# A change to a kernel

A Trainium2 kernel in Tile. Each change is traced through the code before it is run; then its result is given, and at the end why.

## The inputs

From the reference program:

~~~python
D_MODEL = 1024
BATCH = 1
SEQ = 512
DEPTH = 1
DEC_BATCH = 8
DEC_SEQ = 1
PAST_LEN = 1024
PAGE_SIZE = 128
A_HEADS = 4
A_HEAD_DIM = 64
A_QK_DIM = 2 * A_HEAD_DIM
A_V_DIM = 2 * A_HEAD_DIM
A_WIDTH = A_HEADS * A_V_DIM
R_HEAD = 64
R_HEADS = 8
R_WIDTH = R_HEADS * R_HEAD
R_LORA_W = 64
R_LORA_A = 64
R_LORA_G = 128
R_SHIFT_W = 3 * R_WIDTH + R_LORA_W + R_LORA_A + R_LORA_G
D_FF = -(-8 * D_MODEL // (3 * 256)) * 256
OFF_Q = 0
OFF_K = OFF_Q + A_HEADS * A_QK_DIM
OFF_V = OFF_K + A_HEADS * A_QK_DIM
OFF_R = OFF_V + A_WIDTH
OFF_G = OFF_R + R_SHIFT_W
IN_WIDTH = OFF_G + 2 * D_MODEL
Q_BLOCK = 128
NORM_EPS = 1e-6
GN_EPS = 64e-5
kernel_name = "griffin_diffattn_rwkv7_swiglu_step"
_first_inputs = setup_inputs
_narrow_inputs = setup_inputs
~~~

The reference program's inputs, by name, type and shape:

~~~text
x_prompt: float32 [1, 512, 1024]
x_sample: float32 [8, 1, 1024]
cache_k: float32 [1, 80, 128, 4, 128]
cache_v: float32 [1, 80, 128, 4, 128]
page_table: int32 [8, 8]
state_wkv: float32 [1, 8, 8, 64, 64]
state_shift: float32 [1, 8, 1792]
norm_mix: float32 [1, 1024]
w_in: float32 [1, 1024, 5376]
q_gain: float32 [1, 64]
k_gain: float32 [1, 64]
lambda_q1: float32 [1, 64]
lambda_k1: float32 [1, 64]
lambda_q2: float32 [1, 64]
lambda_k2: float32 [1, 64]
attn_out_gain: float32 [1, 128]
w_pa: float32 [1, 512, 1024]
shift_mu: float32 [1, 1792]
w0: float32 [1, 512]
w2: float32 [1, 64, 512]
a0: float32 [1, 512]
a2: float32 [1, 64, 512]
g2: float32 [1, 128, 512]
k_k: float32 [1, 512]
k_a: float32 [1, 512]
r_k: float32 [1, 8, 64]
gn_w: float32 [1, 512]
gn_b: float32 [1, 512]
w_pb: float32 [1, 512, 1024]
w_out: float32 [1, 1024, 1024]
norm_ffn: float32 [1, 1024]
w_gate: float32 [1, 1024, 2816]
w_up: float32 [1, 1024, 2816]
w_down: float32 [1, 2816, 1024]
~~~

## The kernel

This version passes the check below. Parts that the changes do not touch are left out, as marked.

~~~python
import math
from contextlib import ExitStack
import numpy as np
import concourse.bass as bass
import concourse.tile as tile
from concourse import mybir
F32 = mybir.dt.float32
F32R = mybir.dt.float32r
I32 = mybir.dt.int32
AF = mybir.ActivationFunctionType
ALU = mybir.AluOpType
AX = mybir.AxisListType
PSUM = bass.MemoryType.PSUM
DRAM = bass.MemoryType.DRAM
D = 1024
T = 520
TP = 512
# ... lines 18 to 25 left out
NPOOL = 80
# ... lines 27 to 30 left out
NEG = -1.0e30
# ... lines 32 to 41 left out
CC = {"eps": 0, "gneps": 1, "ln256": 2, "slope": 3, "nslope": 4, "c0": 5, "c1": 6}
# ... lines 43 to 46 left out
def host_consts():
    f = np.float32
    p = np.arange(128)
    c = {}
    c["ident"] = np.eye(128, dtype=f)
    c["ones"] = np.ones((128, 128), f)
    c["blk"] = (p[:, None] // 64 == p[None, :] // 64).astype(f)
    s, t = p[:, None], p[None, :]
    same = s // C == t // C
    excl = (same & (s < t)).astype(f)
    incl = (same & (s <= t)).astype(f)
    tri = np.stack([excl.reshape(128, 4, C), incl.reshape(128, 4, C)], axis=2)
    c["tri"] = np.ascontiguousarray(tri.reshape(128, 256))
    r, q, r2 = p % 32, np.arange(64) // 32, np.arange(64) % 32
# ... lines 61 to 75 stand in the diff
    sv = (pb[:, None, None] == np.arange(8)[None, None, :]) & (ph[:, None, None] == np.arange(4)[None, :, None])
    c["selv"] = sv.astype(f).reshape(128, 32)
    cc = np.zeros((128, NCC), f)
    cc[:, 0] = EPS
    cc[:, 1] = GN_EPS
    cc[:, 2] = 8 * math.log(2.0)
    hh = (p // 2) % 4
    cc[:, 3] = np.array(SLOPE)[hh]
    cc[:, 4] = -np.array(SLOPE)[hh]
    cc[:, 5] = (p % 2 == 0)
# ... lines 86 to 97 stand in the diff
        'snq': 2076,
        'solve': 1848,
        'srwkv': 1570,
        'ak': 3233,
        'snew': 1650,
        'V0': 616,
        'V1': 626,
        'V2': 636,
# ... lines 106 to 119 left out
 'W': {'gate0': 'p',
# ... lines 121 to 133 left out
       'gate8': 'p',
       'gate9': 'p',
       'k': 'd',
       'lora': 'd',
       'prep0': 'p',
       'prep1': 'p',
       'prep2': 'p',
       'prep3': 'p',
# ... lines 142 to 148 stand in the diff
 'raw': 2,
# ... lines 150 to 156 stand in the diff
 'SC': 1}
def body(ctx, tc, A):
    nc = tc.nc
    act, dve, pool, pe, sp = nc.scalar, nc.vector, nc.gpsimd, nc.tensor, nc.sync
    cst = ctx.enter_context(tc.tile_pool(name="cst", bufs=1))
    wp = ctx.enter_context(tc.tile_pool(name="wp", bufs=2))
    xp = ctx.enter_context(tc.tile_pool(name="xp", bufs=1))
    dp = ctx.enter_context(tc.tile_pool(name="dp", bufs=1, space=DRAM))
    p1 = ExitStack()
    psp = p1.enter_context(tc.tile_pool(name="psp", bufs=1, space=PSUM))
    c1 = p1.enter_context(tc.tile_pool(name="c1", bufs=1))
    wk = p1.enter_context(tc.tile_pool(name="wk", bufs=1))
    wload_eng = [dve]
    def Q4(st, name):
        return wk.tile([128, 1040], F32, tag="Q4", bufs=BUFS["Q4"], name=name)
    def T2(st, name, dt=F32):
        return wk.tile([128, T], dt, tag="T2" + st, bufs=BUFS["T2" + st], name=name)
    def SM(st, name, shape, bufs=2):
        return wk.tile(list(shape), F32, tag="sm" + st + name, bufs=bufs, name=name)
    def PS(st):
        return psp.tile([128, 512], F32, tag="S" + st, bufs=BUFS["S" + st], name="ps" + st)
    def PS32(st):
        return PS(st)[:, :32].rearrange("p (h b) -> p h b", h=4)
    def dram(name, shape):
        return dp.tile(shape, F32, name=name)
    gd = dram("gd", [128, 32, 32])
    bkd = dram("bkd", [8, 128, 512])
    vtd = dram("vtd", [512, 512])
    wrd = dram("wrd", [8, 128, 4, 128])
    bvd = dram("bvd", [128, 4, 520])
    td = dram("td", [128, 32, 32])
# ... lines 188 to 194 stand in the diff
        a = A[name]
        t = pool_.tile([rows] + list(a.shape[1:]), F32, name="c_" + name)
        sp.dma_start(out=t, in_=a)
        return t
    def tload(st, name, rows=128):
        t = T2(st, "c_" + name)[0:rows, :TP]
        sp.dma_start(out=t, in_=A[name])
        return t
    with tc.high_priority():
        PVT = load(cst, "pv")
        CCT = load(cst, "cc")
        ONES = load(cst, "ones")
    RSTD = cst.tile([128, T], F32, name="RSTD")
# ... lines 208 to 212 left out
    def bc(ap, n):
        return ap.unsqueeze(2).to_broadcast([ap.shape[0], ap.shape[1], n])
    def wload(src, ncol):
        eng = wload_eng[0]
        with tc.high_priority():
            raw = wp.tile([128, 1024], F32, tag="raw", bufs=BUFS["raw"], name="raw")
            sp.dma_start(out=raw[:, :ncol], in_=src)
            r = []
            for o in range(0, ncol, 512):
                n = min(512, ncol - o)
                hi = wp.tile([128, 512], F32R, tag="whi", bufs=BUFS["w"], name="whi")
                act.copy(out=hi[:, :n], in_=raw[:, o:o + n])
                lo = wp.tile([128, 512], F32R, tag="wlo", bufs=BUFS["w"], name="wlo")
                eng.tensor_tensor(out=lo[:, :n], in0=raw[:, o:o + n], in1=hi.bitcast(F32)[:, :n], op=ALU.subtract)
                r += [(hi[:, i:i + 128], lo[:, i:i + 128]) for i in range(0, n, 128)]
        return r
    HALF = [slice(0, HF), slice(HF, T)]
    def dense_half(ps, wts, xhl, c, first=True, last=True):
        n = len(wts)
        for k in range(n):
            whi, wlo = wts[k]
            xhi, xlo = xhl[k]
# ... lines 235 to 237 left out
    first = list(PLAN["FIRST"])
    def PD():
        if first:
            return PS(first.pop(0))[:, :HF]
        return psp.tile([128, 512], F32, tag="D", bufs=BUFS["D"], name="psD")[:, :HF]
    def dense(wts, xhl, evac):
        for c in HALF:
            ps = PD()
            dense_half(ps, wts, xhl, c)
            with tc.high_priority():
                evac(ps, c)
    def split(src, hi, lo, scale=None):
        if scale is None:
            act.copy(out=hi, in_=src)
            dve.tensor_tensor(out=lo, in0=src, in1=hi.bitcast(F32), op=ALU.subtract)
        else:
            act.activation(out=hi, in_=src, func=AF.Copy, scale=scale)
            dve.scalar_tensor_tensor(out=lo, in0=src, scalar=scale, in1=hi.bitcast(F32), op0=ALU.mult, op1=ALU.subtract)
# ... lines 256 to 268 left out
    def rsq(out, t, in_, n, eps):
        if eps is None:
            lut(out=out, in_=in_, func=AF.Ln, scale=65536.0)
            lut(out=out, in_=out, func=AF.Exp, scale=-0.5, bias=cc("ln256")[0:out.shape[0]])
        else:
            lut(out=out, in_=in_, func=AF.Ln, scale=1.0 / n, bias=cc(eps)[0:out.shape[0]])
            lut(out=out, in_=out, func=AF.Exp, scale=-0.5)
# ... lines 276 to 278 left out
        else:
            dve.scalar_tensor_tensor(out=t, in0=in_, scalar=float(n * EPSV[eps]), in1=t, op0=ALU.add, op1=ALU.mult)
        dve.scalar_tensor_tensor(out=out, in0=t, scalar=-3.0 * n, in1=out, op0=ALU.add, op1=ALU.mult)
# ... lines 282 to 285 left out
    X = xp.tile([128, 8, 2 * T], F32R, tag="X", name="X")
    XHI, XLO = X[:, :, :T], X[:, :, T:]
    xhl = [(XHI[:, k, :], XLO[:, k, :]) for k in range(8)]
    early = {}
    def x_stage():
# ... lines 291 to 294 left out
        for k in range(8):
# ... lines 296 to 298 left out
            if k == PLAN["PRE"]:
                early[24] = wload(A["w_in"][24], 1024)
# ... lines 301 to 303 left out
            if k:
                dve.tensor_tensor(out=xa, in0=xa, in1=sq, op=ALU.add)
        for c in HALF:
            ps = PS("A")[:, :HF]
            pe.matmul(out=ps, lhsT=ONES, rhs=xa[:, c], start=True, stop=True)
            rsq(RSTD[:, c], T2("A", "rt")[:, :HF], ps, D, "eps")
    x_stage()
    BLK = load(c1, "blk")
    IDENT = load(c1, "ident")
# ... lines 313 to 337 left out
    def lora():
# ... lines 339 to 352 left out
        ps = PS("R")
        pe.matmul(out=ps[0:8, :], lhsT=th[0:65, TP:T], rhs=W2A, start=True, stop=True)
        lut(out=sgs[0:8, :TP], in_=ps[0:8, :], func=AF.Sigmoid)
        for hp in range(4):
# ... lines 357 to 360 left out
        ps = PS32("R")
        for hp in range(4):
# ... lines 363 to 369 left out
    DT = c1.tile([128, 16, 4], F32, name="DT")
# ... lines 371 to 375 left out
    def prep(hp):
        tiles = []
# ... lines 378 to 385 left out
        for q in range(2):
# ... lines 387 to 390 left out
            lut(out=e, in_=ps.rearrange("p g x -> p (g x)"), func=AF.Exp, scale=-CDEC)
            lut(out=e3[:, q * 256:(q + 1) * 256].rearrange("p (c t) -> p c t", t=C),
                in_=ps.rearrange("p g (c i t) -> p (g c) i t", c=4, i=2)[:, :, 1, :], func=AF.Exp, scale=CDEC)
            e = e.rearrange("p (c i t) -> p c i t", i=2, t=C)
            act.copy(out=DT[:, 8 * q:8 * q + 8, hp], in_=e[:, :, 1, C - 1])
            e12.append(e)
        inv, nt = T2("R", "kinv")[:, :TP], T2("R", "knt")[:, :TP]
        act.activation(out=nt, in_=kv, func=AF.Square, scale=pv("k_k", hp))
        ps = PS("R")
# ... lines 400 to 407 left out
        dve.tensor_scalar(out=kp, in0=a, scalar1=pv("k_a", hp), scalar2=OKA[:, hp:hp + 1], op0=ALU.mult, op1=ALU.add)
# ... lines 409 to 423 left out
        for h2 in range(2):
            r0, h = 64 * h2, 2 * hp + h2
            ps = PS("R").rearrange("p (a c) -> p a c", a=8)
            for p in range(8):
                for e in range(2):
                    c = slice(64 * e, 64 * e + 64)
                    pe.matmul(out=ps[c, PI(p), :], lhsT=bkp[p // 4][r0:r0 + 64, p % 4, c], rhs=arp[p // 4][r0:r0 + 64, p % 4, c],
                              start=True, stop=True)
            dve.tensor_tensor(out=G[:, h], in0=ps, in1=MASKG.unsqueeze(1).to_broadcast([128, 8, 64]), op=ALU.mult)
            for e in range(2):
                act.dma_start(out=gd.rearrange("(e p h) s t -> e h s p t", e=2, h=8)[e, h], in_=G[64 * e:64 * e + 32, h, :, 0:32])
        yield
        ac = T2("R", "ac")[:, :TP]
        for q in range(2):
            pool.tensor_tensor(out=bks[q], in0=bks[q], in1=bc(DT[:, 8 * q:8 * q + 8, hp], 64), op=ALU.mult)
            act.dma_start(out=wrd[4 * q:4 * q + 4, :, hp, :].rearrange("a p c -> p a c"), in_=arp[q])
            act.copy(out=ac[:, q * 256:(q + 1) * 256].rearrange("p (c t) -> p c t", t=C), in_=ars[q][:, :, 0, :])
        ps = PS("R")
        for g in range(4):
            pe.transpose(out=ps[:, g * 128:(g + 1) * 128], in_=ac[:, g * 128:(g + 1) * 128], identity=IDENT)
        act.copy(out=AT[:, :, hp * 128:(hp + 1) * 128], in_=ps.rearrange("p (g c) -> p g c", g=4))
        for q in range(2):
            ps = PS("R")
            for i in range(4):
                pe.transpose(out=ps[:, i * 128:(i + 1) * 128], in_=bkp[q][:, i, :], identity=IDENT)
            t = T2("R", "bst")[:, :TP]
            act.copy(out=t, in_=ps)
            act.dma_start(out=bkd[4 * q:4 * q + 4, :, hp * 128:(hp + 1) * 128].rearrange("a p c -> p a c"),
                          in_=t.rearrange("p (a c) -> p a c", a=4))
        ps = PS("R")
        for g in range(4):
            pe.transpose(out=ps[:, g * 128:(g + 1) * 128], in_=vv[:, g * 128:(g + 1) * 128], identity=IDENT)
        t = T2("R", "vst")[:, :TP]
        act.copy(out=t, in_=ps)
        act.dma_start(out=vtd[:, hp * 128:(hp + 1) * 128].rearrange("(a p) c -> p a c", p=128), in_=t.rearrange("p (a c) -> p a c", a=4))
        dve.scalar_tensor_tensor(out=kp, in0=rv, scalar=pv("r_k", hp), in1=kp, op0=ALU.mult, op1=ALU.mult)
        ps = PS("R")
# ... lines 461 to 463 left out
    SV = c1.tile([128, 5, 64], F32, name="SV")
    SVV = c1.tile([128, 32], F32, name="SVV")
    def sample_vec():
        kS, rS, vS = KRV[:, 0], KRV[:, 1], KRV[:, 2]
        vec = SM("R", "vec", [128, 4, 5, NB], 1)
        def s32(name):
            return SM("R", name, [128, 4, NB], 1)
        kks, ksq = s32("kks"), s32("ksq")
        dve.tensor_tensor(out=kks, in0=kS, in1=bc(pv("k_k", 0, 4), NB), op=ALU.mult)
        act.activation(out=ksq, in_=kks, func=AF.Square)
        ps = PS32("R")
# ... lines 475 to 481 left out
        dve.tensor_tensor(out=kks, in0=aS, in1=bc(pv("k_a", 0, 4), NB), op=ALU.mult)
        dve.tensor_tensor(out=kks, in0=kks, in1=bc(OKA, NB), op=ALU.add)
# ... lines 484 to 486 left out
        dve.tensor_tensor(out=ksq, in0=rS, in1=bc(pv("r_k", 0, 4), NB), op=ALU.mult)
        dve.tensor_tensor(out=ksq, in0=ksq, in1=vec[:, :, 2, :], op=ALU.mult)
        ps = PS32("R")
# ... lines 490 to 493 left out
        ps = PS("R")
        for hp in range(4):
            pe.transpose(out=ps[0:40, hp * 128:(hp + 1) * 128], in_=vec[:, hp, :, :], identity=IDENT)
        svt = T2("R", "svt")
        act.copy(out=svt[0:40, :TP], in_=ps[0:40, :])
        act.dma_start(out=sd, in_=svt[0:40, :TP])
        sdv = sd.rearrange("(v b) (h j) -> (b h) v j", b=8, j=64)
        sdi = sd.rearrange("(v b) (h i j) -> v i (b h) j", b=8, i=2, j=32)
        for i in range(2):
# ... lines 503 to 511 stand in the diff
        rr = Q4("R", "rr")[:, :1024]
        pool.memset(rr, 0.0)
        pool.memset(rr[:, 0:1024:33], 1.0)
        rr = rr.rearrange("p (s t) -> p s t", t=C)
        tmpr = Q4("R", "tmpr")
        for s in range(C - 1):
            n, m = s + 1, C - 1 - s
            tv = tmpr[:, :n * m].rearrange("p (a b) -> p a b", b=m)
            dve.tensor_tensor(out=tv, in0=rr[:, 0:n, s:s + 1].to_broadcast([128, n, m]),
                              in1=au[:, s:s + 1, s + 1:C].to_broadcast([128, n, m]), op=ALU.mult)
            dve.tensor_tensor(out=rr[:, 0:n, s + 1:C], in0=rr[:, 0:n, s + 1:C], in1=tv, op=ALU.add)
        act.dma_start(out=td, in_=rr)
        for e in range(2):
            for pp in range(2):
                r0 = 32 * (2 * pp + e)
                u0 = 64 * e + 32 * pp
                act.dma_start(out=TT[r0:r0 + 32].rearrange("s g h t -> s (g h) t"), in_=td[u0:u0 + 32].rearrange("u s t -> s u t"))
    YBN = []
    GNW = scaled("gn_w", 4, -1.0 / 128)
    def gnorm(y, rows, c0):
        yv = y[0:rows, :TP].rearrange("p (h i) -> p h i", i=64)
        mean = SM("R", "gmean", [128, 8])
        dve.tensor_reduce(out=mean[0:rows], in_=yv, axis=AX.X, op=ALU.add)
        act.mul(out=mean[0:rows], in_=mean[0:rows], mul=1.0 / 64)
        dve.tensor_tensor(out=yv, in0=yv, in1=bc(mean[0:rows], 64), op=ALU.subtract)
        sq = wk.tile([128, TP], F32, tag="gsq", bufs=1, name="gsq")[0:rows]
        act.activation(out=sq, in_=y[0:rows, :TP], func=AF.Square)
        var = SM("R", "gvar", [128, 8])
        dve.tensor_reduce(out=var[0:rows], in_=sq.rearrange("p (h i) -> p h i", i=64), axis=AX.X, op=ALU.add)
        rs, nt = SM("R", "grs", [128, 8]), SM("R", "gnt", [128, 8])
        rsq(rs[0:rows], nt[0:rows], var[0:rows], 64.0, "gneps")
        dve.tensor_tensor(out=yv, in0=yv, in1=bc(rs[0:rows], 64), op=ALU.mult)
        ps = PS("R")
        for hp in range(4):
            pe.transpose(out=ps[:, hp * 128:hp * 128 + rows], in_=y[0:rows, hp * 128:(hp + 1) * 128], identity=IDENT[0:rows, 0:rows])
        for hp in range(4):
            dve.tensor_scalar(out=YBN[hp][:, c0:c0 + rows], in0=ps[:, hp * 128:hp * 128 + rows], scalar1=GNW[:, hp:hp + 1],
                              scalar2=pv("gn_b", hp), op0=ALU.mult, op1=ALU.add)
    def sample_rwkv():
        sa, ysr = SM("R", "sa", [128, 32], 1), SM("R", "ysr", [128, 32], 1)
        def vb(i):
            return SV[:, i:i + 1, :].to_broadcast([128, 8, 64])
        for q in range(4):
            c = slice(8 * q, 8 * q + 8)
            S = T2("R", "S")[:, :TP].rearrange("p (i j) -> p i j", j=64)
            tmp = T2("R", "Stmp")[:, :TP].rearrange("p (i j) -> p i j", j=64)
            act.dma_start(out=S, in_=A["wkv"][:, c, :])
            pool.tensor_tensor(out=tmp, in0=S, in1=vb(0), op=ALU.mult)
            dve.tensor_reduce(out=sa[:, c], in_=tmp, axis=AX.X, op=ALU.add)
            pool.tensor_tensor(out=S, in0=S, in1=vb(4), op=ALU.mult)
            pool.tensor_tensor(out=tmp, in0=bc(sa[:, c], 64), in1=vb(1), op=ALU.mult)
            pool.tensor_tensor(out=S, in0=S, in1=tmp, op=ALU.add)
            pool.tensor_tensor(out=tmp, in0=bc(SVV[:, c], 64), in1=vb(2), op=ALU.mult)
            pool.tensor_tensor(out=S, in0=S, in1=tmp, op=ALU.add)
            act.dma_start(out=A["o_wkvs"][:, c, :], in_=S)
            pool.tensor_tensor(out=tmp, in0=S, in1=vb(3), op=ALU.mult)
            dve.tensor_reduce(out=ysr[:, c], in_=tmp, axis=AX.X, op=ALU.add)
        act.dma_start(out=yd, in_=ysr)
        ys = wk.tile([128, TP], F32, tag="yg", bufs=2, name="ys")
# ... lines 571 to 574 left out
    st = {}
    def scan_ak(g):
        uvs = []
        ps = PS("R")
        for pp in range(2):
# ... lines 580 to 582 left out
            for e in range(2):
                k = slice(64 * e + 32, 64 * e + 64)
                act.dma_start(out=uv[k, :TP], in_=vtd[p * 64 + e * 32:p * 64 + e * 32 + 32, :])
            for h in range(8):
                for e in range(2):
                    k, o = slice(64 * e + 32, 64 * e + 64), 32 * (2 * pp + e)
                    pe.matmul(out=ps[o:o + 32, h * 64:h * 64 + 64], lhsT=G[k, h, PI(p), 0:32], rhs=uv[k, h * 64:h * 64 + 64],
                              start=True, stop=True)
        ak = T2("R", "ak")[:, :TP]
        act.copy(out=ak, in_=ps)
        return ak, uvs
    def scan_u0(g, ak):
        ps = PS("R")
        for h in range(8):
            for cc4 in range(4):
                k = slice(32 * cc4, 32 * cc4 + 32)
                pe.matmul(out=ps[k, h * 64:h * 64 + 64], lhsT=TT[k, g, h, :], rhs=ak[k, h * 64:h * 64 + 64], start=True, stop=True)
        u0 = T2("R", "u0")[:, :TP]
        act.copy(out=u0, in_=ps)
        return u0
    def scan_w(p):
        g, pp = p // 2, p % 2
        bt = T2("R", "bt")
        act.dma_start(out=bt[:, :TP], in_=bkd[p])
        wr = T2("R", "wr")[:, :TP].rearrange("p (h e i t) -> p h e i t", h=4, e=2, i=2)
        act.dma_start(out=wr.rearrange("p h e i t -> p h (e i t)"), in_=wrd[p])
        for e in range(2):
            k = slice(32 * (2 * pp + e), 32 * (2 * pp + e) + 32)
            ps = PS("R")[:, :128].rearrange("p (h x) -> p h x", h=4)
            for h in range(8):
                o = 64 * (h % 2)
                pe.matmul(out=ps[o:o + 64, h // 2, :], lhsT=AT[k, g, h * 64:h * 64 + 64], rhs=TT[k, g, h, :], start=True, stop=True)
            act.copy(out=wr[:, :, e, 0, :], in_=ps)
        return bt, wr
    def scan_chain(p, bt, wr, uv, u0):
        pp = p % 2
        b0 = 64 * pp
        if pp == 0:
            st["y"] = wk.tile([128, TP], F32, tag="yg", bufs=2, name="yg")
        yg = st["y"]
        for e in range(2):
            c = 2 * p + e
            r0, w0 = 64 * e, 32 * (2 * pp + e)
# ... lines 626 to 634 stand in the diff
                dve.tensor_copy(out=uv[r0:r0 + 32, :TP], in_=u0[w0:w0 + 32, :])
                pool.memset(yg[0:32, :], 0.0)
            ps = PS("C")[:, :256].rearrange("p (h x) -> p h x", h=4)
            for h in range(8):
                j0 = 64 * (h % 2)
# ... lines 640 to 657 stand in the diff
        yg = st["y"]
        ps = PS("R")
        for h in range(8):
            for e in range(2):
                k, o = slice(64 * e, 64 * e + 64), b0 + 32 * e
                pe.matmul(out=ps[o:o + 32, h * 64:h * 64 + 64], lhsT=G[k, h, PI(p), 32:64], rhs=uv[k, h * 64:h * 64 + 64],
                          start=True, stop=True)
        yr = yg[b0:b0 + 64, :TP]
        dve.tensor_tensor(out=yr, in0=ps[b0:b0 + 64, :], in1=yr, op=ALU.add)
# ... lines 667 to 675 stand in the diff
    def qk_proj(lst, n0, h, gain, xs, nm):
        x = T2("A", nm)
        lst.append(x)
        proj(n0 + h, x)
        pool.tensor_copy(out=xs[:, h, :], in_=x[:, TP:])
        y, t = T2("A", "qsq")[:, :TP], T2("A", "qnt")[:, :TP]
        act.activation(out=t, in_=x[:, :TP], func=AF.Square)
        ps = PS("A")
# ... lines 684 to 686 left out
    def qk_norm_s(x, gain):
        y, t = SM("A", "s32", [128, 4, NB]), SM("A", "t32", [128, 4, NB])
        act.activation(out=t, in_=x, func=AF.Square)
        ps = PS32("A")
# ... lines 691 to 694 left out
    GQ = c1.tile([128, 4], F32, name="GQ")
# ... lines 696 to 702 left out
    CF = c1.tile([128, 2], F32, name="CF")
    CFS = c1.tile([128, 1], F32, name="CFS")
    GO = c1.tile([128, 1], F32, name="GO")
    def lam():
        LV = T2("A", "lamv")[:, :256].rearrange("p (a b c) -> p a b c", a=2, b=2)
        act.dma_start(out=LV, in_=A["lamv"])
        lp = SM("A", "lp", [128, 2, 64], 1)
        dve.tensor_tensor(out=lp, in0=LV[:, :, 0, :], in1=LV[:, :, 1, :], op=ALU.mult)
        ls = SM("A", "ls", [128, 2], 1)
        dve.tensor_reduce(out=ls, in_=lp, axis=AX.X, op=ALU.add)
        lut(out=ls, in_=ls, func=AF.Exp)
        dve.tensor_tensor(out=CF[:, 1:2], in0=ls[:, 1:2], in1=ls[:, 0:1], op=ALU.subtract)
        dve.tensor_scalar(out=CF[:, 1:2], in0=CF[:, 1:2], scalar1=-LAM0, scalar2=None, op0=ALU.add)
        dve.memset(CF[:, 0:1], 1.0)
        dve.scalar_tensor_tensor(out=CFS, in0=cc("c1"), scalar=CF[:, 1:2], in1=cc("c0"), op0=ALU.mult, op1=ALU.add)
# ... lines 718 to 725 left out
    def v_proj(h):
# ... lines 727 to 729 left out
        ps = PS("A")
        for kb in range(4):
            pe.transpose(out=ps[:, kb * 128:(kb + 1) * 128], in_=vh[:, kb * 128:(kb + 1) * 128], identity=IDENT)
        VT.append(T2("A", "VT")[:, :TP])
        act.copy(out=VT[h], in_=ps)
        ps = PS("A")
        pe.transpose(out=ps[0:8, 0:128], in_=vh[:, TP:], identity=IDENT)
        act.copy(out=vs[:, h * 128:(h + 1) * 128], in_=ps[0:8, 0:128])
    def attn(h):
        ot = T2("A", "ot")[:, :TP]
        for qt in range(4):
            n = 128 * (qt + 1)
            mx = SM("A", "mx", [128, 2])
            zz = SM("A", "zz", [128, 2])
            es = []
            for c in range(2):
                ps = PS("A")
# ... lines 747 to 749 left out
                dve.tensor_tensor_reduce(out=e[:, :n], in0=ps[:, :n], in1=st["abase"][:, 512 - n:512], scale=1.0, scalar=-3.0e38,
                                         op0=ALU.add, op1=ALU.max, accum_out=mx[:, c:c + 1])
                es.append(e)
            nb = SM("A", "nb", [128, 2])
            act.mul(out=nb, in_=mx, mul=-SLOPE[h])
            for c in range(2):
                lut(out=es[c][:, :n], in_=es[c][:, :n], func=AF.Exp, scale=SLOPE[h], bias=nb[:, c:c + 1],
                               accum_out=zz[:, c:c + 1])
            dve.reciprocal(out=zz, in_=zz)
            dve.tensor_tensor(out=zz, in0=zz, in1=CF, op=ALU.mult)
            act.activation(out=es[0][:, :n], in_=es[0][:, :n], func=AF.Copy, scale=zz[:, 0:1])
            dve.scalar_tensor_tensor(out=es[0][:, :n], in0=es[1][:, :n], scalar=zz[:, 1:2], in1=es[0][:, :n], op0=ALU.mult, op1=ALU.add)
            ps = PS("A")
            for kb in range(qt + 1):
                pe.transpose(out=ps[:, kb * 128:(kb + 1) * 128], in_=es[0][:, kb * 128:(kb + 1) * 128], identity=IDENT)
            act.copy(out=es[1][:, :n], in_=ps[:, :n])
            ps = PS("A")
            for kb in range(qt + 1):
                pe.matmul(out=ps[:, :128], lhsT=VT[h][:, kb * 128:(kb + 1) * 128], rhs=es[1][:, kb * 128:(kb + 1) * 128],
                          start=(kb == 0), stop=(kb == qt))
            act.copy(out=ot[:, qt * 128:(qt + 1) * 128], in_=ps[:, :128])
            yield
# ... lines 772 to 785 stand in the diff
        return nc.values_load(PTAB[0:1, i:i + 1], engines={mybir.EngineType.SP}, min_val=0, max_val=NPOOL - 1,
                              skip_runtime_bounds_check_because="the page table holds page numbers of the pool")
    def load_pages(src, b, pg, nm):
        t = Q4("B", nm)[:, :1024].rearrange("p (a c) -> p a c", a=2)
        for i in range(2):
# ... lines 791 to 837 stand in the diff
        lut(out=ss, in_=ss, func=AF.Exp, scale=cc("slope")[0:64], bias=nbs[:, 0:1], accum_out=nbs[:, 1:2])
        dve.reciprocal(out=nbs[:, 1:2], in_=nbs[:, 1:2])
        dve.tensor_tensor(out=nbs[:, 1:2], in0=nbs[:, 1:2], in1=CFS[0:64], op=ALU.mult)
        dve.tensor_scalar(out=ss, in0=ss, scalar1=nbs[:, 1:2], scalar2=None, op0=ALU.mult)
        ps = PS("B")
        for pg in range(8):
            pe.matmul(out=ps[:, pg * 32:(pg + 1) * 32], lhsT=ss[:, pg * 128:(pg + 1) * 128], rhs=SEL, start=True, stop=True)
        pe.matmul(out=ps[0:8, 256:288], lhsT=ss[:, 1024:1032], rhs=SEL, start=True, stop=True)
        ptm = []
        for pg in range(8):
            if pg % 2 == 0:
                pt2 = T2("A", "ptm")[:, :TP].rearrange("p (a b c) -> p a b c", a=2, b=8)
            ptm.append(pt2[:, pg % 2])
            dve.tensor_tensor(out=ptm[pg], in0=ps[:, pg * 32:(pg + 1) * 32].unsqueeze(1).to_broadcast([128, 8, 32]),
                              in1=BMASK.rearrange("p (b c) -> p b c", b=8), op=ALU.mult)
        pn = SM("A", "pn", [8, 32], 1)
        dve.tensor_copy(out=pn, in_=ps[0:8, 256:288])
        return ptm, pn
    def sample_v(b, O, ptm):
        for pg in range(0, 8, 2):
            vt = load_pages(A["cache_v"], b, pg, "vt")
            for i in range(2):
                q = 32 * ((pg + i) % 4)
                pe.matmul(out=O[q:q + 32, :], lhsT=ptm[pg + i][:, b, :], rhs=vt[:, i, :],
                          start=(b == 0 and pg < 4), stop=(b == 7 and pg >= 4 and q > 0))
            yield
    def sample_out(O, pn, vs):
        SELV = load(c1, "selv")
        pe.matmul(out=O[0:32, :], lhsT=pn, rhs=vs, start=False, stop=True)
        os_ = T2("A", "os")[:, :TP]
        act.copy(out=os_, in_=O)
        ps = PS32("B")
        for h in range(4):
            pe.matmul(out=ps[:, h, :], lhsT=os_[:, h * 128:(h + 1) * 128], rhs=SELV[:, h * 8:(h + 1) * 8], start=True, stop=True)
        oS = SM("A", "oS", [128, 4, NB], 1)
        act.copy(out=oS, in_=ps)
        return oS
    def attn_final(oS):
        y, t = SM("A", "s32", [128, 4, NB]), SM("A", "t32", [128, 4, NB])
        act.activation(out=t, in_=oS, func=AF.Square)
        ps = PS32("B")
# ... lines 879 to 884 left out
    def rwkv_out():
        G2 = tload("R", "g2")
        gps = SM("R", "gps", [128, 4, NB], 1)
        ps = PS32("R")
        for hp in range(4):
            pe.matmul(out=ps[:, hp, :], lhsT=G2[:, hp * 128:(hp + 1) * 128], rhs=SGX[:, TP:], start=True, stop=True)
        act.copy(out=gps, in_=ps)
        for hp in range(4):
            bv = T2("R", "bvl")
            act.dma_start(out=bv, in_=bvd[:, hp, :])
            ps = PS("R")
            pe.matmul(out=ps, lhsT=G2[:, hp * 128:(hp + 1) * 128], rhs=SGX[:, :TP], start=True, stop=True)
            YHI.append(T2("R", "YHI", F32R))
            YLO.append(T2("R", "YLO", F32R))
            dve.tensor_tensor(out=bv, in0=YBN[hp], in1=bv, op=ALU.add)
            dve.tensor_tensor(out=bv[:, :TP], in0=bv[:, :TP], in1=ps, op=ALU.mult)
            dve.tensor_tensor(out=bv[:, TP:], in0=bv[:, TP:], in1=gps[:, hp, :], op=ALU.mult)
# ... lines 902 to 908 stand in the diff
            pass
    lst = {}
    def seg_lora():
        lora()
    def seg_prep(hp):
        run(prep(hp))
    def seg_svec():
        sample_vec()
    def seg_solve():
        solve()
        for hp in range(4):
# ... lines 920 to 922 left out
    def seg_ak():
        lst["ak"] = scan_ak(0)
    def seg_scan():
        ak, uvs = lst["ak"]
        nxt = scan_w(0), scan_u0(0, ak), uvs
        for p in range(8):
            g, pp = p // 2, p % 2
            (bt, wr), u0, uvs = nxt
            if p < 7:
                w = scan_w(p + 1)
                if pp == 1:
                    ak, uvs2 = scan_ak(g + 1)
                    nxt = w, scan_u0(g + 1, ak), uvs2
                else:
                    nxt = w, u0, uvs
            with tc.high_priority():
                scan_chain(p, bt, wr, uvs[pp], u0)
            scan_post(p, uvs[pp])
    def seg_q():
        for h in range(4):
            qk_proj(qT, 0, h, gq, QS, "qT")
        qk_norm_s(QS, gq)
    def seg_k():
        for h in range(4):
            qk_proj(kA, 4, h, gk, KS, "kA")
            act.dma_start(out=A["o_k"][:, h, :TP], in_=kA[h][:, :TP])
        qk_norm_s(KS, gk)
        act.dma_start(out=A["o_k"][:, :, TP:], in_=KS)
# ... lines 951 to 971 stand in the diff
    def seg_sout():
        lst["oS"] = sample_out(lst["O"], lst["pn"], vs)
    def seg_fin():
        attn_final(lst["oS"])
    def seg_rout():
        rwkv_out()
    def seg_gate(n):
        gates(n)
    for nm in PLAN["ORD"]:
        base = PLAN["PR"].get(nm)
        wload_eng[0] = {"p": pool, "d": dve}[PLAN["W"].get(nm, "d")]
        m = nm.rstrip("0123456789")
        f = locals()["seg_" + m]
        args = (int(nm[len(m):]),) if m != nm else ()
# ... lines 986 to 990 left out
    wload_eng[0] = {"p": pool, "d": dve}[PLAN["W"]["pab"]]
    M = xp.tile([128, 8, 2 * T], F32R, tag="X", name="M")
    ohl = list(zip(OHI, OLO))
    yhl = list(zip(YHI, YLO))
    table(SIGM)
    for n in range(8):
        wts = wload(A["w_pab"][n], 1024)
        ga, gb = T2("R", "ga"), T2("R", "gb")
# ... lines 999 to 1005 stand in the diff
                dve.tensor_tensor(out=gg[:, c], in0=ps, in1=gg[:, c], op=ALU.mult)
            return evac
        dense(wts[:4], ohl, evg(ga))
        dense(wts[4:], yhl, evg(gb))
        dve.tensor_tensor(out=ga, in0=ga, in1=gb, op=ALU.add)
        split(ga, M[:, n, :T], M[:, n, T:])
    p1.close()
# ... lines 1013 to 1024 left out
    def dense3(ps, wts, x, k0=0, nk=8):
# ... lines 1026 to 1033 left out
    WH = [(slice(0, WA), 0, slice(0, WA)), (slice(WA, T), 1, slice(0, T - WA))]
    WL = [(slice(0, WB), 1, slice(T - WA, WA)), (slice(WB, T), 2, slice(0, WC))]
    def add(ps, dst, parts):
        for c, i, w in parts:
            dve.tensor_tensor(out=dst[:, c], in0=ps[:, i, w], in1=dst[:, c], op=ALU.add)
    for n in range(8):
        xt = FT("xr")
        sp.dma_start(out=xt, in_=A["xT"][:, n, :])
        ps = PW()
        dense3(ps, wload(A["w_out"][n], 1024), M)
        with tc.high_priority():
            add(ps, xt, WH + WL)
# ... lines 1046 to 1048 left out
        if n > 0:
            dve.tensor_tensor(out=acc, in0=acc, in1=sq, op=ALU.add)
        split(xt, F[:, n, :T], F[:, n, T:], gf[:, n:n + 1])
    table(LNEXP)
    for c in HALF:
        ps = pf.tile([128, 512], F32, tag="N", bufs=2, name="psN")[:, :HF]
        pe.matmul(out=ps, lhsT=ONES, rhs=acc[:, c], start=True, stop=True)
        rsq(RSTD[:, c], FT("rt")[:, :HF], ps, D, "eps")
    table("silu_and_others")
    for n in range(NF):
        gt, ut = FT("gt2"), FT("ut")
        def column(w, dst):
            ps = PW()
            dense3(ps, wload(w[n], 1024), F)
            with tc.high_priority():
                for c, i, w in WL:
                    act.copy(out=dst[:, c], in_=ps[:, i, w])
                add(ps, dst, WH)
                dve.tensor_tensor(out=dst, in0=dst, in1=RSTD, op=ALU.mult)
        column(A["w_gate"], gt)
        lut(out=gt, in_=gt, func=AF.Silu)
        column(A["w_up"], ut)
        dve.tensor_tensor(out=ut, in0=ut, in1=gt, op=ALU.mult)
        split(ut, HH[:, n, :T], HH[:, n, T:])
    for n in range(8):
        xt = FT("xr2")
        sp.dma_start(out=xt, in_=x1d[:, n, :])
        ps = PW()
        k0 = 0
        for m in (8, 8, 6):
            dense3(ps, wload(A["w_down"][n, :, k0 * 128:(k0 + m) * 128], m * 128), HH, k0, NF)
            k0 += m
        add(ps, xt, WL + WH)
        for c, _, _ in WH:
            sp.dma_start(out=A["o_y"][:, n, c], in_=xt[:, c])
def host_inputs(inp):
    f = np.asarray
    c = host_consts()
    def cm(a, n):
        return f(a).reshape(n, 128).T
    def wt(w, kt):
        k, n = w.shape
        return w.reshape(kt, 128, n // 128, 128).transpose(2, 1, 0, 3).reshape(n // 128, 128, kt * 128)
    x = np.concatenate([f(inp["x_prompt"]).reshape(TP, D), f(inp["x_sample"]).reshape(NB, D)], 0)
    c["xT"] = x.T.reshape(8, 128, T).transpose(1, 0, 2)
    c["w_in"] = wt(f(inp["w_in"])[0], 8)
    c["w_pab"] = np.concatenate([wt(f(inp["w_pa"])[0], 4), wt(f(inp["w_pb"])[0], 4)], 2)
    c["w_out"] = wt(f(inp["w_out"])[0], 8)
    c["w_gate"] = wt(f(inp["w_gate"])[0], 8)
    c["w_up"] = wt(f(inp["w_up"])[0], 8)
    c["w_down"] = wt(f(inp["w_down"])[0], NF)
    tw = lambda a: np.concatenate([f(a).reshape(64, 1)] * 2, 0)
    c["pv"] = np.concatenate([cm(inp["norm_mix"], 8), cm(inp["norm_ffn"], 8), cm(inp["shift_mu"], 14), cm(inp["a0"], 4),
                              cm(inp["k_k"], 4), cm(inp["k_a"], 4), cm(inp["r_k"], 4), cm(inp["gn_w"], 4), cm(inp["gn_b"], 4),
                              tw(inp["q_gain"]), tw(inp["k_gain"]), cm(inp["attn_out_gain"], 1)], 1)
    lam = np.stack([f(inp[n]).reshape(64) for n in ("lambda_q1", "lambda_k1", "lambda_q2", "lambda_k2")]).reshape(1, 2, 2, 64)
    c["lamv"] = np.broadcast_to(lam, (128, 2, 2, 64))
    c["w2a"] = np.concatenate([f(inp["w2"])[0], f(inp["w0"]).reshape(1, 512)], 0)
    a2 = f(inp["a2"])[0]
    c["a2p"] = np.concatenate([a2, a2], 0)
# ... lines 1109 to 1115 stand in the diff
OUTS = {"o_y": (128, 8, T), "o_k": (128, 4, T), "o_v": (128, 4, T), "o_wkvp": (128, 4, 64), "o_shift": (128, 14, 9),
        "o_wkvs": (128, 32, 64)}
def host_outputs(r):
    y = r["o_y"].transpose(2, 1, 0).reshape(T, D)
    def kv(a):
        a = a.transpose(2, 1, 0)
        return a[:TP].reshape(1, 1, TP, H, 128).copy(), a[TP:].reshape(1, NB, 1, H, 128).copy()
    kp, ks = kv(r["o_k"])
    vp, vs = kv(r["o_v"])
    wp = r["o_wkvp"].reshape(2, 64, 4, 64).transpose(2, 0, 3, 1).reshape(1, 1, RH, 64, 64).copy()
    sh = r["o_shift"].transpose(2, 1, 0).reshape(9, 1792)
    ws = r["o_wkvs"].reshape(2, NB, RH, 32, 64).transpose(1, 2, 0, 3, 4).reshape(1, NB, RH, 64, 64).copy()
    return (y[:TP].reshape(1, TP, D).copy(), y[TP:].reshape(NB, 1, D).copy(), kp, vp, wp, sh[0].reshape(1, 1, 1792).copy(),
            ks, vs, ws, sh[1:].reshape(1, NB, 1792).copy())
# ... lines 1130 to 1134 left out
    A = {n: nc.dram_tensor(n, a.shape, mybir.dt.from_np(a.dtype), kind="ExternalInput").ap() for n, a in arrays.items()}
    for n, s in OUTS.items():
        A[n] = nc.dram_tensor(n, s, F32, kind="ExternalOutput").ap()
# ... lines 1138 to 1142 left out
~~~

## The check

Each version is built for the chip and then run in the instruction-level simulator with its race detector on. The run must end, and the outputs must be finite and agree with the reference within bounds. A version can fail by a data race, a semaphore race, a deadlock, NaN or inf, wrong values, a read of memory that it has not written, or a refusal by the build. The simulator fills memory that was never written with NaN and refuses most reads of bytes that still belong to an earlier tile. Tile gives a tile its slot at its first write; tiles of one tag take their slots in the order in which the code first writes them, while other ready work may be reordered; a deadlock over slots is found when the kernel is built.

## Change 1, to the kernel above

~~~diff
--- before.py
+++ after.py
@@ -61,15 +61,13 @@
     c["maskg"] = np.where(q[None, :] == 0, r[:, None] < r2[None, :], r[:, None] <= r2[None, :]).astype(f)
     u = np.arange(512)[None, :] - 384
     c["abase"] = np.where(u <= p[:, None], -(p[:, None] - u), NEG).astype(f)
+    b, h = np.arange(64) // 8, (np.arange(64) // 2) % 4
     sb = np.zeros((64, 1032), f)
     sb[:, :1024] = -(1024 - np.arange(1024))[None, :]
+    sb[:, 1024:] = np.where(b[:, None] == np.arange(8)[None, :], 0.0, NEG)
     c["sbias"] = sb
-    b, h = np.arange(64) // 8, (np.arange(64) // 2) % 4
     bh = b * 4 + h
     c["sel"] = (bh[:, None] == np.arange(32)[None, :]).astype(f)
-    dm = (np.arange(8)[:, None] == b[None, :]).astype(f)
-    c["dmask"] = dm
-    c["dneg"] = ((1 - dm) * NEG).astype(f)
     m = (np.arange(8)[:, None] == (np.arange(32) // 4)[None, :]).astype(f).reshape(1, 256)
     c["bmask"] = np.ascontiguousarray(np.broadcast_to(m, (128, 256)))
     pb, ph = (p % 32) // 4, p % 4
@@ -86,12 +84,11 @@
     cc[:, 6] = (p % 2 == 1)
     c["cc"] = cc
     return c
-PLAN = {'ORD': ['lora', 'q', 'snq', 'prep0', 'prep1', 'prep2', 'prep3', 'svec', 'solve', 'srwkv', 'k', 'K7', 'v', 'ak',
-         'snew', 'attn0', 'attn1', 'K2', 'K1', 'attn2', 'K3', 'K0', 'K4', 'K5', 'K6', 'soft', 'V0', 'V1', 'scan',
+PLAN = {'ORD': ['lora', 'q', 'snq', 'prep0', 'prep1', 'prep2', 'prep3', 'svec', 'solve', 'srwkv', 'k', 'snew', 'K0', 'v', 'ak',
+         'attn0', 'attn1', 'K1', 'K2', 'attn2', 'K3', 'K4', 'K5', 'K6', 'K7', 'soft', 'V0', 'V1', 'scan',
          'V2', 'attn3', 'V3', 'gate14', 'gate2', 'V4', 'V5', 'V6', 'V7', 'sout', 'gate3', 'gate0', 'gate4', 'gate5',
          'gate6', 'gate7', 'gate9', 'gate10', 'gate8', 'gate1', 'gate13', 'gate11', 'gate12', 'gate15', 'fin',
          'rout'],
- 'KE': 'ppppppppppppppppdppppppppppdpppp',
  'FIRST': 'RRCB',
  'PRE': 1,
  'PR': {'lora': 3298,
@@ -142,7 +139,7 @@
        'q': 'p',
        'v': 'p',
        'pab': 'd'}}
-BUFS = {'Q4': 5,
+BUFS = {'Q4': 4,
  'T2R': 13,
  'T2A': 16,
  'T2D': 2,
@@ -150,7 +147,6 @@
  'w': 2,
  'D': 2,
  'pc': 2,
- 'T2B': 1,
  'SR': 2,
  'SA': 2,
  'SB': 1,
@@ -188,7 +184,6 @@
     sd = dram("sd", [40, 512])
     wd = dram("wd", [8, 512])
     yd = dram("yd", [128, 32])
-    qd = dram("qd", [8, 512])
     gad = dram("gad", [16, 128, 520])
     x1d = dram("x1d", [128, 8, 520])
     def load(pool_, name, rows=128):
@@ -503,9 +498,7 @@
             act.dma_start(out=SV[64 * i:64 * i + 64, 0:4, :], in_=sdv[:, 0:4, :])
             act.dma_start(out=SV[64 * i:64 * i + 64, 4, :], in_=wd.rearrange("b (h j) -> (b h) j", j=64))
             act.dma_start(out=SVV[64 * i:64 * i + 64, :], in_=sdi[4, i])
-    STB = [c1.tile([128, 4, 128], F32, name=f"STB{i}") for i in range(2)]
-    for t in STB:
-        pool.memset(t, 0.0)
+    STB = [c1.tile([128, 4, 64], F32, name=f"STB{i}") for i in range(2)]
     def solve():
         au = Q4("R", "au")[:, :1024].rearrange("p (s t) -> p s t", t=C)
         act.dma_start(out=au, in_=gd)
@@ -626,9 +619,10 @@
             if c > 0:
                 old = st["S"]
                 sc = PS("C")
-                for hp in range(4):
-                    pe.matmul(out=sc[r0:r0 + 64, hp * 128:hp * 128 + 128], lhsT=wr[:, hp, e, :, :], rhs=old[:, hp, :],
-                              start=True, stop=True)
+                for h in range(8):
+                    j0 = 64 * (h % 2)
+                    pe.matmul(out=sc[r0:r0 + 64, h * 64:h * 64 + 64], lhsT=wr[j0:j0 + 64, h // 2, e, :, :],
+                              rhs=old[j0:j0 + 64, h // 2, :], start=True, stop=True)
                 dve.tensor_tensor(out=uv[r0:r0 + 32, :TP], in0=sc[r0:r0 + 32, :], in1=u0[w0:w0 + 32, :], op=ALU.add)
                 act.copy(out=yg[b0 + 32 * e:b0 + 32 * e + 32, :TP], in_=sc[r0 + 32:r0 + 64, :])
             else:
@@ -640,18 +634,14 @@
                 pe.matmul(out=ps[j0:j0 + 64, h // 2, :], lhsT=bt[r0:r0 + 64, h * 64:h * 64 + 64],
                           rhs=uv[r0:r0 + 64, h * 64:h * 64 + 64], start=True, stop=True)
             new = STB[c % 2]
-            for i in range(2):
-                q = slice(64 * i, 64 * i + 64)
-                if c > 0:
-                    dve.tensor_tensor(out=new[q, :, q], in0=ps[q], in1=st["SD"][q], op=ALU.add)
-                else:
-                    dve.tensor_copy(out=new[q, :, q], in_=ps[q])
+            if c > 0:
+                dve.tensor_tensor(out=new, in0=ps, in1=st["SD"], op=ALU.add)
+            else:
+                dve.tensor_copy(out=new, in_=ps)
             st["S"] = new
             if c < 15:
                 SD = SM("R", "SD", [128, 4, 64])
-                for i in range(2):
-                    q = slice(64 * i, 64 * i + 64)
-                    dve.tensor_tensor(out=SD[q], in0=new[q, :, q], in1=bc(DT[q, c + 1, :], 64), op=ALU.mult)
+                dve.tensor_tensor(out=SD, in0=new, in1=bc(DT[:, c + 1, :], 64), op=ALU.mult)
                 st["SD"] = SD
     def scan_post(p, uv):
         g, b0 = p // 2, 64 * (p % 2)
@@ -667,9 +657,7 @@
         if p % 2 == 1:
             gnorm(yg, 128, g * 128)
         if p == 7:
-            for i in range(2):
-                q = slice(64 * i, 64 * i + 64)
-                act.dma_start(out=A["o_wkvp"][q], in_=st["S"][q, :, q])
+            act.dma_start(out=A["o_wkvp"], in_=st["S"])
     qT, kA = [], []
     QS = c1.tile([128, 4, NB], F32, name="QS")
     KS = c1.tile([128, 4, NB], F32, name="KS")
@@ -772,14 +760,9 @@
         OHI.append(T2("A", "OHI", F32R))
         OLO.append(T2("A", "OLO", F32R))
         onorm(ot, OHI[h][:, :TP], OLO[h][:, :TP], T2("A", "osq")[:, :TP], T2("A", "ont")[:, :TP], PS("A"))
-    def tokmajor(x, nm):
-        ps = PS("A")
-        for h in range(4):
-            pe.transpose(out=ps[0:8, h * 128:(h + 1) * 128], in_=x[:, h, :], identity=IDENT)
-        t = T2("A", nm)[0:8, :TP]
-        act.copy(out=t, in_=ps[0:8, :])
-        return t
-    SCT = c1.tile([128, 8, 64], F32, name="SCT")
+    QBF = c1.tile([128, 1056], F32, name="QB")
+    pool.memset(QBF, 0.0)
+    QB = QBF[:, :1024].rearrange("p (b h m) -> p b h m", b=8, h=4)
     PTAB = c1.tile([1, 64], I32, name="PTAB")
     act.dma_start(out=PTAB, in_=A["page_table"])
     def page(i):
@@ -791,47 +774,46 @@
             v = page(b * 8 + pg + i)
             sp.dma_start(out=t[:, i, :], in_=src[bass.ds(v, 1)].rearrange("o p c -> (o p) c"))
         return t
-    def sample_k(b):
-        qb = T2("B", "qb")[:, :TP]
-        act.dma_start(out=qb, in_=qd[b:b + 1, :].to_broadcast([128, TP]))
-        for pg in range(0, 8, 2):
-            kt = load_pages(A["cache_k"], b, pg, "kt")
-            pr = Q4("B", "pr")[:, :1024]
-            {"p": pool, "d": dve}[PLAN["KE"][b * 4 + pg // 2]].tensor_tensor(out=pr.rearrange("p (a c) -> p a c", a=2), in0=kt,
-                               in1=qb.unsqueeze(1).to_broadcast([128, 2, TP]), op=ALU.mult)
-            dve.tensor_reduce(out=SCT[:, pg:pg + 2, b * 8:b * 8 + 8], in_=pr.rearrange("p (a c d) -> p a c d", a=2, d=64),
-                              axis=AX.X, op=ALU.add)
-            yield
-    def sample_new(qs):
-        ks = tokmajor(KS, "ks")
-        DMASK = load(c1, "dmask", 8)
-        DNEG = load(c1, "dneg", 8)
-        dve.tensor_tensor(out=ks, in0=qs, in1=ks, op=ALU.mult)
-        s8 = SM("A", "s8", [8, 8], 1)
-        dve.tensor_reduce(out=s8, in_=ks.rearrange("p (c d) -> p c d", d=64), axis=AX.X, op=ALU.add)
-        sne = SM("A", "sne", [8, 64], 1)
-        dve.tensor_tensor(out=sne.rearrange("p (b c) -> p b c", b=8), in0=s8.unsqueeze(1).to_broadcast([8, 8, 8]),
-                          in1=DMASK.rearrange("p (b c) -> p b c", b=8), op=ALU.mult)
-        dve.tensor_tensor(out=sne, in0=sne, in1=DNEG, op=ALU.add)
-        return sne
-    def sample_soft(sne):
+    def sample_q():
+        for g in range(2):
+            d = QBF[:, 512 * g:512 * g + 544].rearrange("p (b h x) -> p b h x", b=4, h=4)
+            for c in range(2):
+                r = slice(64 * c, 64 * c + 64)
+                dve.tensor_copy(out=d[r, :, :, c], in_=QS[r, :, 4 * g:4 * g + 4].rearrange("p h b -> p b h"))
+    BORD = [0, 4, 1, 5, 2, 6, 3, 7]
+    def sample_k(n):
+        if n % 4 == 0:
+            st["sk"] = PS("B")
+        ps, o = st["sk"], 256 * (n // 2 % 2)
+        for b in BORD[4 * (n % 2):4 * (n % 2) + 4]:
+            kt = load_pages(A["cache_k"], b, 2 * (n // 2), "kt").rearrange("p a (h t) -> p a h t", h=4)
+            r = 32 * (b // 4)
+            for h in range(4):
+                pe.matmul(out=ps[r:r + 32, o:o + 256].rearrange("p (a t) -> p a t", a=2), lhsT=QB[:, b, h, :], rhs=kt[:, :, h, :],
+                          start=(b % 4 == 0 and h == 0), stop=(b % 4 == 3 and h == 3))
+        if n % 4 == 3:
+            sample_row(n // 4, ps, 512)
+    def sample_row(i, ps, n):
+        c = slice(512 * i, 512 * i + n)
+        dve.tensor_tensor_reduce(out=st["ss"][:, c], in0=ps[0:64, :n], in1=st["sbias"][:, c], scale=1.0, scalar=-3.0e38,
+                                 op0=ALU.add, op1=ALU.max, accum_out=st["m3"][:, i:i + 1])
+    def sample_rows():
+        st["sbias"] = wk.tile([64, 1032], F32, tag="sbias", name="sbias")
+        act.dma_start(out=st["sbias"], in_=A["sbias"])
+        st["ss"] = wk.tile([64, 1032], F32, tag="ss", name="ss")
+        st["m3"] = SM("A", "m3", [64, 4], 1)
+    def sample_new():
+        ps = PS("B")
+        for b in BORD:
+            r = 32 * (b // 4)
+            for h in range(4):
+                pe.matmul(out=ps[r:r + 32, 0:8], lhsT=QB[:, b, h, :], rhs=KS[:, h, :],
+                          start=(b % 4 == 0 and h == 0), stop=(b % 4 == 3 and h == 3))
+        sample_row(2, ps, 8)
+    def sample_soft():
         SEL = load(c1, "sel", 64)
         BMASK = load(c1, "bmask")
-        sbias = Q4("B", "sbias")[0:64, :1032]
-        act.dma_start(out=sbias, in_=A["sbias"])
-        ss = Q4("B", "ss")[0:64, :1032]
-        m3 = SM("A", "m3", [64, 4], 1)
-        for half in range(3):
-            ps = PS("B")
-            if half < 2:
-                n = 512
-                for i in range(4):
-                    pe.transpose(out=ps[0:64, i * 128:(i + 1) * 128], in_=SCT[:, half * 4 + i, :], identity=IDENT)
-            else:
-                n = 8
-                pe.transpose(out=ps[0:64, 0:8], in_=sne, identity=IDENT[0:8, 0:8])
-            dve.tensor_tensor_reduce(out=ss[:, half * 512:half * 512 + n], in0=ps[0:64, :n], in1=sbias[:, half * 512:half * 512 + n],
-                                     scale=1.0, scalar=-3.0e38, op0=ALU.add, op1=ALU.max, accum_out=m3[:, half:half + 1])
+        ss, m3 = st["ss"], st["m3"]
         dve.tensor_reduce(out=m3[:, 3:4], in_=m3[:, 0:3], axis=AX.X, op=ALU.max)
         nbs = SM("A", "nbs", [64, 2], 1)
         dve.tensor_tensor(out=nbs[:, 0:1], in0=m3[:, 3:4], in1=cc("nslope")[0:64], op=ALU.mult)
@@ -902,7 +884,7 @@
             split(bv, YHI[hp], YLO[hp])
     def gates(n):
         gt = wk.tile([128, T + 8], F32, tag="pc", bufs=BUFS["pc"], name="gt")[:, :T]
-        dense(wload(A["w_in"][26 + n], 1024), xhl, lambda ps, c: act.copy(out=gt[:, c], in_=ps))
+        dense(wload(A["w_in"][26 + n], 1024), xhl, lambda ps, c: dve.tensor_tensor(out=gt[:, c], in0=ps, in1=RSTD[:, c], op=ALU.mult))
         act.dma_start(out=gad[n], in_=gt)
     def run(gen):
         for _ in gen or ():
@@ -951,21 +933,21 @@
     VT = []
     vs = c1.tile([8, 512], F32, name="vs")
     def seg_snq():
-        lst["qs"] = tokmajor(QS, "qs")
-        act.dma_start(out=qd, in_=lst["qs"])
+        sample_q()
+        sample_rows()
     def seg_snew():
-        lst["sne"] = sample_new(lst["qs"])
+        sample_new()
     def seg_v():
         for h in range(4):
             v_proj(h)
         lam()
         st["abase"] = load(c1, "abase")
     def seg_K(b):
-        run(sample_k(b))
+        sample_k(b)
     def seg_attn(h):
         run(attn(h))
     def seg_soft():
-        lst["ptm"], lst["pn"] = sample_soft(lst["sne"])
+        lst["ptm"], lst["pn"] = sample_soft()
         lst["O"] = PS("B")
     def seg_V(b):
         run(sample_v(b, lst["O"], lst["ptm"]))
@@ -999,7 +981,6 @@
         sp.dma_start(out=ga, in_=gad[n])
         sp.dma_start(out=gb, in_=gad[8 + n])
         for gg in (ga, gb):
-            pool.tensor_tensor(out=gg, in0=gg, in1=RSTD, op=ALU.mult)
             lut(out=gg, in_=gg, func=AF.Sigmoid)
         def evg(gg):
             def evac(ps, c):
@@ -1109,7 +1090,7 @@
     c["g2"] = f(inp["g2"])[0]
     c["shs"] = f(inp["state_shift"])[0].reshape(NB, 14, 128).transpose(2, 1, 0)
     c["wkv"] = f(inp["state_wkv"])[0].reshape(64, 2, 32, 64).transpose(1, 0, 2, 3).reshape(128, 32, 64)
-    c["cache_k"] = f(inp["cache_k"])[0].reshape(NPOOL, 128, 512)
+    c["cache_k"] = f(inp["cache_k"])[0].transpose(0, 3, 2, 1).reshape(NPOOL, 128, 512)
     c["cache_v"] = f(inp["cache_v"])[0].reshape(NPOOL, 128, 512)
     c["page_table"] = f(inp["page_table"]).reshape(1, 64)
     return {n: np.ascontiguousarray(a) for n, a in c.items()}
~~~

### Trace

1. Hunks in order.
- `host_consts`: `sbias[:, 1024:]` becomes 0 or `NEG`; `dmask` and `dneg` go.
- `PLAN`: `snew` and `K0` to `K7` reordered; `KE` goes.
- `BUFS`: `Q4` 5 to 4; `T2B` goes. DRAM `qd` goes.
- `STB`: [128,4,128] with memset becomes [128,4,64] without.
- `scan_chain`: 4 matmuls with K=128 into `sc` (tag `SC`, one PSUM bank) become 8 with K=64.
- State update, `SD` and the `o_wkvp` store now cover 128 partitions at once.
- `tokmajor` and `SCT` go; `QBF` [128,1056] is added with a pool memset.
- New `sample_q`, `sample_k`, `sample_row`, `sample_rows`, `sample_new`: PSUM tag `SB` (1 slot), tiles `sbias`, `ss`, `m3`, tag `Q4`.
- `gates`: the `RSTD` multiply moves into the evacuation; the later pool multiply goes.
- `cache_k`: host transpose.

2. `STB` without memset. Is any byte read before it is written? At c=0, `dve.tensor_copy(out=new, in_=ps)` writes all of `STB[0]`. The `ps` view [128,4,64] is fully written: h=0..7 cover partitions 0-63 and 64-127 for `h // 2` = 0..3. At c=1, `old` is `STB[0]` and `new` is `STB[1]`, written whole. At c=15 `STB[1]` goes to `o_wkvp` (128,4,64), the same shape. The zeros only served the off-diagonal blocks, which no longer exist.

3. Values of the new `sc` matmuls. The old column for head h=2hp+i was `hp*128 + 64*i + x` = `h*64 + x`. The old contraction over 128 rows reduced to rows 64i..64i+63, since the rest of that column block was zero. The new line contracts rows `j0:j0+64` into columns `h*64:h*64+64`. Both operands start at `j0`. The arithmetic agrees.

4. PSUM placement of the same matmuls. `sc = PS("C")` is [128,512] fp32, 2 KiB per partition, one bank. The line is `pe.matmul(out=sc[r0:r0 + 64, h * 64:h * 64 + 64], lhsT=wr[j0:j0 + 64, ...], rhs=old[j0:j0 + 64, ...])`. First execution is p=0, e=1, c=1, r0=64:
- h=0: operands on partitions 0-63, row tile 0; output partitions 64-127, columns 0-63.
- h=1: operands on partitions 64-127, row tile 64; output partitions 64-127, columns 64-127.
- h=2: row tile 0 again, columns 128-191.
- h=7: row tile 64, columns 448-511.

At c=2, r0=0, and all eight land on partitions 0-63; c=15 repeats c=1. Consecutive matmuls therefore come from different row tiles and write the same bank and the same two quadrants.

5. Does anything keep h=0 and h=1 apart in time? The Trainium skill, "TensorE: Matmul & The Clock Gate", states that matmuls in distinct row groups run concurrently, a few nanoseconds apart. They start and end in order, but they overlap. The Trainium skill, "PSUM — Partial Sum Buffer", states that different row tiles must not access one bank at once, and that two such writes of one tiling mode to one bank × quadrant raise the collision, measured from 4 fp32 columns upward; each matmul here has 64. Disjoint columns give no protection. Tile gives two TensorE instructions queue order only, and the two matmuls share no bytes. Nothing is printed between them inside the `for h` loop.

6. Does the unchanged code contain the same pattern, which would weaken step 5?
- `prep`: rows `r0` are fixed per `ps`.
- `scan_w`: rows `k` are fixed per `ps`.
- The state matmul: rows `r0` are fixed.
- `scan_ak`: rows 32 and 96 alternate, but into quadrants `2*pp` and `2*pp+1`.
- `scan_u0`: row tile `k` writes quadrant `k`.
- `scan_post`: rows 0 and 64 write `b0` and `b0+32`.

Within one `ps` tile, every printed matmul of the passing version keeps different row tiles on different quadrants. The old `sc` matmuls used all 128 rows. Within one PSUM tile, the new loop is the only printed place where two row tiles share a bank × quadrant. This is an unordered PSUM bank conflict at each of c=1..15.

7. `QBF` layout. Reading: `QB[:, b, h, m]` is column `128b + 32h + m`. Writing: `d` spans 544 columns as b'(4) × h(4) × x(34), so the column is `512g + 136b' + 34h + c`. That equals `128(4g+b') + 32h + (8b' + 2h + c)`, so m = 8b'+2h+c. The largest case b'=3, h=3, c=1 gives m=31 and column 511+512g. The view for g=1 ends at 1056, the tile's width. The output row `32*(b//4) + m` equals 8b+2h+c, matching the host's `b = row//8`, `h = (row//2)%4`. Partitions 64c..64c+63 carry component c; the memset supplies the zeros elsewhere. Input and output of the copy start on the same partition. `QS` is written in `q`, ahead of `snq`.

8. `sample_k` accumulation groups.
- n=0: new `ps`, o=0, pages 0-1, b=0,4,1,5. `start` fires at b=0 (quadrant 0) and b=4 (quadrant 1).
- n=1: o=0, b=2,6,3,7; `stop` fires at b=3 and b=7.
- n=2: o=256, pages 2-3; `start` clears the bits of columns 0-255, whose groups are finished, and the data stays.
- n=3: closes both groups; `sample_row(0, ps, 512)` reads positions 0-511.
- n=4..7: pages 4-7, then `sample_row(1, ...)`.

All these matmuls use 128 rows, one row tile. The cache becomes [pool, d, h, t], so `rhs=kt[:, :, h, :]` gives columns (a, t), in position order.

9. Slots. With `SB` at one slot the order from `snew` to `soft` is: `snew` tile, released by `sample_row(2)`; `K0`-`K3`; `K4`-`K7`; `soft`. The segments printed between them use `A`, `R` and `D` tags; parts of `v_proj` and `proj` are left out. For `Q4` at 4, `solve` holds `au`, `rr`, `tmpr`, and each `kt` is freed after its four matmuls. `sbias` and `ss` left the tag. No cycle appears in the printed lines.

10. Space per partition. Added: `QBF` 4224, `sbias` 4128, `ss` 4128, total 12480 bytes. Removed: a `Q4` slot 4160, `T2B` 2080, `SCT` 2048, `STB` 2048, `dmask`/`dneg`/`sne` 768, total 11104. Growth is about 1.4 KiB; the overall total cannot be formed.

11. Softmax inputs. `sample_new` has `KS` from `k`, ordered just before it. It writes `ps[0:64, 0:8]`, and the mask leaves column b for row batch b. `ss` columns 0-1031 and `m3[:, 0:3]` are all written before `soft`. Each reduce has one PSUM input.

12. Gates. `gt = ps * RSTD[:, c]` has one PSUM input, and `RSTD` comes from `x_stage`. The removed pool multiply carried the load-to-sigmoid dependency, which Tile redraws from the DMA.

13. Weighing. Steps 2, 3, 7, 8, 11 and 12 close on values and first writes. Step 10 leaves a small chance of a space refusal, and the builder's handling of the conflict in step 5 is not printed. The one fault that follows from the printed lines is the row-tile conflict in `sc`, present on every schedule from c=1. The forecast is a PSUM bank conflict reported as a data race.

Verdict before the run: it fails with a data race (chance of passing: 22 in 100).

### Result

The version failed with a data race.

~~~text
PsumBankConflict: PSUM bank conflict (core 0): PE WRITE(psC_4009) and the earlier PE WRITE(psC_4009) both use PSUM bank 4, partitions 64-95, and nothing orders them: the earlier instruction is PE instruction #2122 and engine PE is only synchronized with PE instructions through #2114. PSUM collision: two Tensor Engine matmuls from different row tiles (stationary operands at SBUF partitions 0 and 64, tiling mode 64x64) write the same PSUM bank quadrant (partitions 64-127 and 64-127) without ordering. The PE array runs different row tiles of one tiling mode concurrently; on trn2 this is NRT error 1004 (PSUM_COLLISION) at 4 or more fp32 columns per matmul and silently wrong sums at 1-2 columns.
Prior Instruction I-4010 :  PE Matmult wait:S[DVE_49]>=417 out=[dt.float32@psC_4009_set+32768:[[512, 64], [1, 64]]] in=[dt.float32@STB0_207_set:[[256, 64], [1, 64]], dt.float32@wr_3913_set+64:[[520, 64], [1, 64]]] start_tensor_calc=True stop_tensor_calc=True tile_size=(64, 64) tile_position=(0, 64) 
Current Instruction I-4011 :  PE Matmult out=[dt.float32@psC_4009_set+32832:[[512, 64], [1, 64]]] in=[dt.float32@STB0_207_set+16384:[[256, 64], [1, 64]], dt.float32@wr_3913_set+33344:[[520, 64], [1, 64]]] start_tensor_calc=True stop_tensor_calc=True tile_size=(64, 64) tile_position=(64, 64) 
~~~

## Trying a fix

Step 5 found this fault. In the message, I-4010 and I-4011 are h=0 and h=1 at c=1: row tiles 0 and 64, both writing partitions 64-127 of psC_4009, bank 4. Each row tile needs its own quadrants; writing at `j0` supplies them without another bank.

~~~diff
--- before.py
+++ after.py
@@ -619,11 +619,15 @@
             if c > 0:
                 old = st["S"]
-                sc = PS("C")
+                sc = PS("C")[:, :256].rearrange("p (h x) -> p h x", h=4)
                 for h in range(8):
                     j0 = 64 * (h % 2)
-                    pe.matmul(out=sc[r0:r0 + 64, h * 64:h * 64 + 64], lhsT=wr[j0:j0 + 64, h // 2, e, :, :],
+                    pe.matmul(out=sc[j0:j0 + 64, h // 2, :], lhsT=wr[j0:j0 + 64, h // 2, e, :, :],
                               rhs=old[j0:j0 + 64, h // 2, :], start=True, stop=True)
-                dve.tensor_tensor(out=uv[r0:r0 + 32, :TP], in0=sc[r0:r0 + 32, :], in1=u0[w0:w0 + 32, :], op=ALU.add)
-                act.copy(out=yg[b0 + 32 * e:b0 + 32 * e + 32, :TP], in_=sc[r0 + 32:r0 + 64, :])
+                uo = uv[r0:r0 + 32, :TP].rearrange("p (h i x) -> p h i x", h=4, i=2)
+                ui = u0[w0:w0 + 32, :].rearrange("p (h i x) -> p h i x", h=4, i=2)
+                yo = yg[b0 + 32 * e:b0 + 32 * e + 32, :TP].rearrange("p (h i x) -> p h i x", h=4, i=2)
+                for i in range(2):
+                    dve.tensor_tensor(out=uo[:, :, i, :], in0=sc[64 * i:64 * i + 32], in1=ui[:, :, i, :], op=ALU.add)
+                    act.copy(out=yo[:, :, i, :], in_=sc[64 * i + 32:64 * i + 64])
             else:
                 dve.tensor_copy(out=uv[r0:r0 + 32, :TP], in_=u0[w0:w0 + 32, :])
~~~

Row tile 0 now writes partitions 0-63 and row tile 64 writes 64-127, as `scan_post` already separates its row tiles. The evacuations put head 2h+i back into columns 64(2h+i), covering every column of `uv` and `yg` for those rows. No tile, slot or byte is added; each c>0 gains one add and one copy. The risks are the strided views and a later fault hidden by the stop in `scan`, both judged small. Chance of passing: 84 in 100.

The patched version passed the check.

The pass confirms that giving each row tile its own partitions cures the conflict; the patched version was not run on a chip. No extra order is added, the two row tiles may still overlap, and the 64-row matmuls stay. It gives up one wide add and copy for two strided ones, which no run tested alone. The line that allocates `uv` is left out, so "every column of `uv`" is shown only for the 512 columns of `uv[r0:r0 + 32, :TP]`.

## Why change 1 failed

The rule comes from the message and from the Trainium skill, "PSUM — Partial Sum Buffer": different row tiles of one tiling mode run concurrently and may not write one bank × quadrant unordered, whatever their columns. Before the change every matmul into `sc` used one 128-row tile, so queue order was enough. A chip would be harmed: at this width the message and the skill page both give error 1004 (not run on a chip).

The trace in hindsight. Steps 4 to 6 decided it and held: they took the first use of `sc`, placed its matmuls by row tile, bank and quadrant, and found nothing to order them. The trace named no second fault, and the patched version showed none.

The runs settle step 13's doubts: the build accepted both the space and the conflict, and the simulator reported the conflict. Step 9 rested partly on left-out lines of `v_proj` and `proj`; the build found no slot deadlock. Step 10 could form no total, and its count is slightly off: it leaves the removed `s8` (32 bytes) out, so the growth is 1344 bytes, about 1.3 KiB. The patch leaves the lines of steps 2, 7, 8 and 12 unchanged, so the pass supports those steps, in the simulator only.

To carry over. When a change splits a 128-row matmul into matmuls whose operands start at different partitions, list the operand start partition, PSUM bank and output quadrants of each. Two different row tiles of one tiling mode writing one bank × quadrant with no ordering collide even on disjoint columns.
